# A change to a kernel

A Trainium2 kernel in raw Bass. Each change is traced through the code before it is run; then its result is given, and at the end why.

## The inputs

From the reference program:

~~~python
D_MODEL = 1024
BATCH = 1
SEQ = 256
DEPTH = 1
EPS = 1e-6
ROPE_THETA = 10000.0
Q_BLOCK = 128
A_HEADS = 8
A_HEAD_DIM = 64
A_WIDTH = A_HEADS * A_HEAD_DIM
MOBA_BLOCK = 256
MOBA_TOPK = 3
B_HEADS = 8
B_NOPE = 64
B_ROPE = 32
B_QK = B_NOPE + B_ROPE
B_V = 64
B_Q_RANK = 384
B_KV_RANK = 256
B_WIDTH = B_HEADS * B_V
D_FF = 4 * D_MODEL
IN_SPLITS = (A_WIDTH, A_WIDTH, A_WIDTH, B_Q_RANK, B_KV_RANK, B_ROPE, D_MODEL, D_MODEL)
IN_WIDTH = sum(IN_SPLITS)
kernel_name = "hybrid_gated_moba_mla_block"
_drawn_inputs = setup_inputs
def setup_inputs(seed: int = 0) -> dict:
    key = jax.random.key(seed)
    ks = jax.random.split(key, 15)
    def dense(k, fan_in, shape):
        return jax.random.normal(k, shape, jnp.float32) * fan_in ** -0.5
    def gain(k, shape):
        return 1.0 + 0.02 * jax.random.normal(k, shape, jnp.float32)
    return {
        "x": jax.random.normal(ks[0], (BATCH, SEQ, D_MODEL), jnp.float32),
        "g_mix": gain(ks[1], (DEPTH, D_MODEL)),
        "w_in": dense(ks[2], D_MODEL, (DEPTH, D_MODEL, IN_WIDTH)),
        "b_gate": 0.02 * jax.random.normal(ks[3], (DEPTH, 2, D_MODEL), jnp.float32),
        "g_cq": gain(ks[4], (DEPTH, B_Q_RANK)),
        "w_q_up": dense(ks[5], B_Q_RANK, (DEPTH, B_Q_RANK, B_HEADS * B_QK)),
        "g_ckv": gain(ks[6], (DEPTH, B_KV_RANK)),
        "w_kv_up": dense(ks[7], B_KV_RANK, (DEPTH, B_KV_RANK, B_HEADS * (B_NOPE + B_V))),
        "w_o_a": dense(ks[8], A_WIDTH, (DEPTH, A_WIDTH, D_MODEL)),
        "w_o_b": dense(ks[9], B_WIDTH, (DEPTH, B_WIDTH, D_MODEL)),
        "w_out": dense(ks[10], D_MODEL, (DEPTH, D_MODEL, D_MODEL)),
        "g_mlp": gain(ks[11], (DEPTH, D_MODEL)),
        "w_ff1": dense(ks[12], D_MODEL, (DEPTH, D_MODEL, D_FF)),
        "w_ff2": dense(ks[13], D_FF, (DEPTH, D_FF, D_MODEL)),
        "g_final": gain(ks[14], (D_MODEL,)),
    }
def setup_inputs(seed=0):
    import zlib
    import numpy as np
    out = dict(_drawn_inputs(seed))
    spreads = {}
    factors = {'g_mix': 8.0, 'b_gate': 8.0, 'g_cq': 8.0, 'g_ckv': 8.0, 'g_mlp': 9.054, 'g_final': 8.278}
    for name, (base, spread) in spreads.items():
        noise = np.random.default_rng([zlib.crc32(name.encode()), seed]).standard_normal(out[name].shape)
        drawn = base * np.exp(spread * noise) if base else spread * noise
        out[name] = jnp.asarray(drawn.astype(out[name].dtype))
    for name, factor in factors.items():
        out[name] = (out[name] * factor).astype(out[name].dtype)
    return out
~~~

## The kernel

This version passes the check below. Parts that the changes do not touch are left out, as marked.

~~~python
from contextlib import ExitStack
import numpy as np
import concourse.bass as bass
from concourse import mybir
F32 = mybir.dt.float32
F32R = mybir.dt.float32r
BF16 = mybir.dt.bfloat16
ALU = mybir.AluOpType
ACT = mybir.ActivationFunctionType
AX_X = mybir.AxisListType.X
P = 128
SEQ, D = 256, 1024
TT = SEQ // P
KT = D // P
# ... lines 15 to 18 left out
Q_RANK, KV_RANK = 384, 256
# ... lines 20 to 26 left out
QUART = 256
HALF = 512
COL_QA, COL_KA, COL_VA = 0, A_WIDTH, 2 * A_WIDTH
COL_CQ = 3 * A_WIDTH
COL_CKV = COL_CQ + Q_RANK
CKV_W = KV_RANK + B_ROPE
COL_GATE = COL_CKV + CKV_W
CQ, CKV, KA, QA, VA, QB0, QB1, KVB0, KVB1, GATE0 = range(10)
NGATE = 2 * D // HALF
CHUNKS = GATE0 + NGATE
SHAPE = {CQ: (Q_RANK, KT), CKV: (CKV_W, KT), KA: (HALF, KT), QA: (HALF, KT), VA: (HALF, KT),
         QB0: (4 * B_QK, 3), QB1: (4 * B_QK, 3), KVB0: (HALF, 2), KVB1: (HALF, 2)}
SHAPE.update({GATE0 + n: (HALF, KT) for n in range(NGATE)})
SLOTS = 4
SLOT_W = 2048
UNITS_OF = {}
_u = 0
for _c in range(CHUNKS):
    _n = 2 if SHAPE[_c][1] == KT else 1
    UNITS_OF[_c] = (_u, _n, SHAPE[_c][1] // _n)
    _u += _n
U_GATE = UNITS_OF[GATE0][0]
U_WO = _u
U_OUT = U_WO + 4
U_FF = U_OUT + 4
FF_CHUNKS = D_FF // HALF
UNITS = U_FF + 4 * FF_CHUNKS
AHEAD = SLOTS - 1
GROUPS = [(path, t, range(h + odd, h + (8 >> t), 2)) for path in range(2) for t in range(TT)
          for h in range(0, 8, 8 >> t) for odd in range(2)]
NG = len(GROUPS)
PAIRS = NG // 2
SCORE_SLOT = (3, 8, 12, 16, 21, 25)
TURN_SLOT = (7, 11, 15, 20, 24, 28)
VALUE_SLOT = (8, 12, 16, 21, 25, 29)
S_BANK = 4
O_GROUP = [max(g for g in range(NG) if GROUPS[g][:2] == (path, t)) for path in range(2) for t in range(TT)]
T_BANK = (6, 4)
O_BANK = 7
QK_BANK = (7, 4, 5, 6)
# ... lines 67 to 78 stand in the diff
LEFTS = 7 * P
B11, T1, B21, B22, T3, T2, T4 = range(7)
P1, P2, P3, P4, P5, P6, P7 = 5, 2, 1, 6, 0, 3, 7
PRODUCTS = ((P1, A11, B11), (P4, A22, T4), (P7, S3, T3), (P5, S1, T1), (P2, A12, B21), (P6, S2, T2), (P3, S4, B22))
FAST = FF_CHUNKS - 1
def rope_tables(dim):
    half = dim // 2
    inv = np.power(np.float32(ROPE_THETA), -np.arange(half, dtype=np.float32) / np.float32(half))
    ang = np.arange(SEQ, dtype=np.float32)[:, None] * inv.astype(np.float32)[None, :]
    cos, sin = np.cos(ang).astype(np.float32), np.sin(ang).astype(np.float32)
    c = np.concatenate([cos, cos], axis=1).reshape(TT, P, dim).transpose(1, 0, 2)
    s = np.concatenate([-sin, sin], axis=1).reshape(TT, P, dim).transpose(1, 0, 2)
    return np.ascontiguousarray(np.stack([c, s], axis=1))
def hybrid_block(nc, x, g_mix, w_in, b_gate, g_cq, w_q_up, g_ckv, w_kv_up, w_o_a, w_o_b, w_out,
                 g_mlp, w_ff1, w_ff2, g_final, rope_a, rope_b, out):
    x_v = x[0].rearrange("(t p) d -> p t d", p=P)
    out_v = out[0].rearrange("(t p) d -> p t d", p=P)
    w_in_v = w_in[0].rearrange("(k p) n -> p k n", p=P)
    w_q_v = w_q_up[0].rearrange("(k p) n -> p k n", p=P)
    w_kv_v = w_kv_up[0].rearrange("(k p) n -> p k n", p=P)
    w_o_v = [w_o_a[0].rearrange("(k p) n -> p k n", p=P), w_o_b[0].rearrange("(k p) n -> p k n", p=P)]
    w_out_v = w_out[0].rearrange("(k p) n -> p k n", p=P)
    w1_v = w_ff1[0].rearrange("(k p) n -> p k n", p=P)
    with ExitStack() as ctx:
        def sb(name, shape, dt):
            return ctx.enter_context(nc.sbuf_tensor(name, shape, dt))
        def sem(name):
            return ctx.enter_context(nc.semaphore(name))
        raw = sb("raw", [P, SLOTS, SLOT_W], F32)
        whi = sb("whi", [P, SLOTS, SLOT_W], F32R)
        wlo = sb("wlo", [P, SLOTS, SLOT_W], F32R)
        xs = sb("xs", [P, TT, D], F32)
        xT_hi = sb("xT_hi", [P, KT, SEQ], F32R)
        xT_lo = sb("xT_lo", [P, KT, SEQ], F32R)
        lat_hi = sb("lat_hi", [P, 8, SEQ], F32R)
        lat_lo = sb("lat_lo", [P, 8, SEQ], F32R)
        qkT_b = sb("qkT_b", [P, 2, 8, SEQ], F32)
# ... lines 116 to 135 left out
        with ExitStack() as mixer:
            gates = mixer.enter_context(nc.sbuf_tensor("gates", [P, TT, 2 * D], F32))
            v_a = mixer.enter_context(nc.sbuf_tensor("v_a", [P, TT, A_WIDTH], F32))
            v_b = mixer.enter_context(nc.sbuf_tensor("v_b", [P, TT, B_HEADS * B_V], F32))
            qkT_a = mixer.enter_context(nc.sbuf_tensor("qkT_a", [P, 2, 4, SEQ], F32))
        t3_raw = sb("t3_raw", [P, 2, HALF], F32)
        t24_raw = sb("t24_raw", [P, 2, HALF], F32)
        t_hi = sb("t_hi", [P, 2, 3 * HALF], F32R)
        t_lo = sb("t_lo", [P, 2, 3 * HALF], F32R)
        ps = ctx.enter_context(nc.psum_tensor("ps", [P, 8, HALF], F32))
        N_MIX, N_CQ, N_CKV, N_MLP, N_FIN = 0, 2, 4, 6, 8
        R_QA, R_QB = 10, 12
        SSQ_MLP, SSQ_FIN = 6, 10
        cq_rows = gates[:, 1, 0:TT * Q_RANK].rearrange("p (t n) -> p t n", t=TT)
        ckv_rows = gates[:, 1, TT * Q_RANK:TT * (Q_RANK + KV_RANK)].rearrange("p (t n) -> p t n", t=TT)
        g_mlp_row = qkT_b[:, 1, 0:4, :].rearrange("p a b -> p (a b)")
        g_fin_row = qkT_b[:, 1, 4:8, :].rearrange("p a b -> p (a b)")
        oT_hi = lat_hi[:, :, :].rearrange("p (path k) s -> p path k s", path=2)
        oT_lo = lat_lo[:, :, :].rearrange("p (path k) s -> p path k s", path=2)
        t3_hi, t3_lo = ([t[:, p, 0:HALF] for p in range(2)] for t in (t_hi, t_lo))
        t24_hi, t24_lo = ([t[:, p, HALF:3 * HALF] for p in range(2)] for t in (t_hi, t_lo))
        left_hi_of = [lat_hi[:, 4 - 4 * p:8 - 4 * p, :].rearrange("p a b -> p (a b)") for p in range(2)]
        left_lo_of = [lat_lo[:, 4 - 4 * p:8 - 4 * p, :].rearrange("p a b -> p (a b)") for p in range(2)]
        left_raw = [rows[:, 2 * p:2 * p + 2, :].rearrange("p a b -> p (a b)") for p in range(2)]
        p1_copy, v_sum, q_sum = t3_raw[:, 0, :], t3_raw[:, 1, :], t24_raw[:, 0, :]
        final_rows = qkT_b[:, 0, :, :].rearrange("p (t a) b -> p t (a b)", t=TT)
        x_landed = [sem(f"x_landed{t}") for t in range(TT)]
        gmix_landed = sem("gmix_landed")
        glat_landed = sem("glat_landed")
        gains_turned = sem("gains_turned")
        gcol_ready = sem("gcol_ready")
        warm_ready = sem("warm_ready")
        tab_landed = sem("tab_landed")
        bias_landed = sem("bias_landed")
        grow_landed = sem("grow_landed")
        k_landed = [sem(f"k_landed{k}") for k in range(3)]
        k_high = sem("k_high")
        k_low = sem("k_low")
        first_landed = sem("first_landed")
        raw_landed = [sem(f"raw_landed{s}") for s in range(SLOTS)]
        out_stored = sem("out_stored")
        zeroed = sem("zeroed")
        const_ready = sem("const_ready")
        whi_ready = sem("whi_ready")
        wlo_ready = sem("wlo_ready")
        chunk_half = sem("chunk_half")
        w2_used = sem("w2_used")
        x_turned = sem("x_turned")
        xT_hi_done = sem("xT_hi_done")
        xT_lo_done = sem("xT_lo_done")
        chunk_done = sem("chunk_done")
        act_read = sem("act_read")
        ssq_done = sem("ssq_done")
        var_done = sem("var_done")
        rstd_done = sem("rstd_done")
        lat_rows = sem("lat_rows")
        latT = sem("latT")
        latT_hi = sem("latT_hi")
        latT_lo = sem("latT_lo")
        rope_part = sem("rope_part")
        rows_dve = sem("rows_dve")
        rows_act = sem("rows_act")
        krope_done = sem("krope_done")
        qk_turned = sem("qk_turned")
        qkT_ready = sem("qkT_ready")
        scored = sem("scored")
        masked = sem("masked")
        max_ready = sem("max_ready")
        p_ready = sem("p_ready")
        p_turned = sem("p_turned")
        pT_ready = sem("pT_ready")
        pv_done = sem("pv_done")
        rrow_ready = sem("rrow_ready")
# ... lines 209 to 281 left out
        def unit_source(u):
            for c in range(CHUNKS):
                first, n, kts = UNITS_OF[c]
                if first <= u < first + n:
# ... lines 286 to 290 left out
                    col = {CQ: COL_CQ, CKV: COL_CKV, KA: COL_KA, QA: COL_QA, VA: COL_VA}.get(
                        c, COL_GATE + (c - GATE0) * HALF)
                    return w_in_v[:, k0:k0 + kts, col:col + w]
# ... lines 294 to 305 left out
        def _(sp):
            def load_unit(u):
                s, src = u % SLOTS, unit_source(u)
                dst = raw[:, s, 0:unit_width(u)].rearrange("p (k n) -> p k n", k=src.shape[1])
                if u >= SLOTS:
                    sp.wait_ge(wlo_ready, 2 * (u - SLOTS) + 2)
                sp.dma_start(dst, src).then_inc(raw_landed[s], 16)
            def load_first(u, k0, k1, landed):
                src = unit_source(u)
                dst = raw[:, u, 0:unit_width(u)].rearrange("p (k n) -> p k n", k=src.shape[1])
                sp.dma_start(dst[:, k0:k1, :], src[:, k0:k1, :]).then_inc(landed, 16)
            def load_x(t):
                sp.dma_start(xs[:, t, :], x_v[:, t, :]).then_inc(x_landed[t], 16)
            def ff_slot(j):
                return raw[:, (U_FF + j) % SLOTS, :]
            def load_w1(c, p):
                if c == 1:
                    sp.wait_ge(wlo_ready, 2 * (U_FF + p) + 2)
                else:
                    sp.wait_ge(w1_lo, 2 * (2 * (c - 2) + p) + 2)
                cols = c * HALF + p * 256
                sp.dma_start(ff_slot(p).rearrange("p (k n) -> p k n", k=KT),
                             w1_v[:, :, cols:cols + 256]).then_inc(raw_landed[(U_FF + p) % SLOTS], 16)
            def w2_rows(c, p):
                f = c * HALF + p * 256
                return w_ff2[0, f:f + 256, :].rearrange("(f p) n -> p f n", p=P)
            def load_w2(c, p):
                if c == 1:
                    sp.wait_ge(wlo_ready, 2 * (U_FF + 2 + p) + 2)
                elif c > 1:
                    sp.wait_ge(w2_lo, 4 * (2 * (c - 2) + p) + 4)
                sp.dma_start(ff_slot(2 + p).rearrange("p (f n) -> p f n", f=2),
                             w2_rows(c, p)).then_inc(raw_landed[(U_FF + 2 + p) % SLOTS], 16)
                if 1 <= c < FAST:
                    sp.dma_start(t3_raw[:, p, :], w2_rows(c, p)[:, 0, HALF:D]).then_inc(t3_landed[p], 16)
# ... lines 341 to 349 stand in the diff
                load_unit(u)
            for p in range(2):
                sp.wait_ge(wlo_ready, 2 * (U_FF + p - SLOTS) + 2)
                sp.dma_start(ff_slot(p).rearrange("p (k n) -> p k n", k=4),
                             w1_v[:, 4 * p:4 * p + 4, 0:HALF]).then_inc(raw_landed[(U_FF + p) % SLOTS], 16)
            for p in range(2):
                sp.wait_ge(wlo_ready, 2 * (U_FF + 2 + p - SLOTS) + 2)
                load_w2(0, p)
            load_w1(1, 0)
            load_w1(1, 1)
            load_w2(1, 0)
            for c in range(1, FAST):
                load_w1(c + 1, 0)
                load_w2(c, 1)
                load_w1(c + 1, 1)
                load_w2(c + 1, 0)
            load_w2(FAST, 1)
            for n in range(2):
                sp.wait_ge(fin_rows_act, n + 1)
                sp.dma_start(out_v[:, 0, n * HALF:(n + 1) * HALF],
                             final_rows[:, 0, n * HALF:(n + 1) * HALF]).then_inc(out_stored, 16)
            for n in range(2):
                cols = slice(HALF + n * QUART, HALF + (n + 1) * QUART)
                sp.wait_ge(fin_rows, n + 1)
                sp.dma_start(out_v[:, 1, cols], final_rows[:, 1, cols]).then_inc(out_stored, 16)
            sp.wait_ge(out_stored, 16 * (TT + 2))
            sp.wait_ge(out_stored_act, 16)
        @block.gpsimd
        def _(pool):
            pool.memset(ident[:, :], 0.0).then_inc(zeroed, 1)
            pool.memset(ident_h[:, :], 0.0).then_inc(zeroed, 1)
            pool.memset(causal[:, :], 0.0).then_inc(zeroed, 1)
            pool.memset(neg_half[:, :], -0.5).then_inc(zeroed, 1)
# ... lines 383 to 412 left out
            inverse_root(ssq[:, N_CQ:N_CQ + TT], N_CQ, TT, Q_RANK)
# ... lines 414 to 423 left out
            def sum_blocks(c, p):
# ... lines 425 to 427 left out
                pool.dma_start(raw[:, s, HALF:2 * HALF], rows_of[:, 0, 0:HALF], accum_op=ALU.add)\
# ... lines 429 to 457 left out
        def _(act):
            def copy(dst, src, scale=1.0):
                return nc.scalar.activation(dst, src, ACT.Copy, scale=scale)
            def high(u, h):
                s, w = u % SLOTS, unit_width(u) // 2
                if u == 1:
                    act.wait_ge((first_landed, raw_landed[1])[h], 16)
                elif h == 0:
                    act.wait_ge(raw_landed[s], 16 * (u // SLOTS + 1))
                    if u >= SLOTS:
                        act.wait_ge(*used(u - SLOTS))
                copy(whi[:, s, h * w:(h + 1) * w], raw[:, s, h * w:(h + 1) * w]).then_inc(whi_ready, 1)
            def high_unit(u):
                high(u, 0)
                high(u, 1)
            def squares(src, n, col, junk):
                nc.scalar.activation(junk, src, ACT.Square, accum_out=ssq[:, col:col + 1]).then_inc(ssq_done, 1)
# ... lines 475 to 477 left out
            def qkT_copy(e):
                act.wait_ge(qk_turned, e + 1)
                bank = QK_BANK[e % 4]
                src = ps[:, bank, :].rearrange("p (b s) -> p b s", b=4)
                if e < 4:
                    which, t = 1 - e // 2, e % 2
                    copy(qkT_a[:, which, :, t * P:(t + 1) * P], src).then_inc(qkT_ready, 1)
                else:
                    which, c, t = (e - 4) // 4, (e - 4) % 4 // 2, e % 2
                    copy(qkT_b[0:B_QK, which, 4 * c:4 * c + 4, t * P:(t + 1) * P],
                         src[0:B_QK, :, :]).then_inc(qkT_ready, 1)
            def up_rows(c, t):
                src = chunk(c, t).rearrange("p (h n) -> p h n", h=4)
                slot = 2 * ((c - QB0) % 2) + t
                dst = rows[:, slot, 0:4 * B_QK].rearrange("p (h n) -> p h n", h=4)
                if c >= KVB0:
                    act.wait_ge(qk_turned, 4 + 2 * (c - KVB0) + t + 1)
                    act.wait_ge(rstd_done, RSTD_CKV)
                    r = rstd[:, N_CKV + t:N_CKV + t + 1]
                    h = 4 * (c - KVB0)
                    copy(v_b[:, t, h * B_V:(h + 4) * B_V].rearrange("p (h n) -> p h n", h=4),
                         src[:, :, B_NOPE:B_NOPE + B_V], r)
                else:
                    act.wait_ge(qk_turned, 2 * (c - QB0) + t + 1)
                    act.wait_ge(rstd_done, RSTD_QB)
                    r = rstd[:, R_QB + t:R_QB + t + 1]
                copy(dst[:, :, 0:B_NOPE], src[:, :, 0:B_NOPE], r).then_inc(rows_act, 1)
            def up_both(c):
                up_rows(c, 0)
                up_rows(c, 1)
            act.dma_start(grow[:, :], g_mix[0].rearrange("(k p) -> k p", p=P)).then_inc(gmix_landed, 16)
            act.wait_ge(zeroed, 4)
            nc.scalar.activation(rrow[:, 0, 0:TT], neg_half[:, :], ACT.Exp)
            act.wait_ge(gains_turned, 1)
# ... lines 512 to 547 stand in the diff
                squares(xs[:, t, :], D, N_MIX + t, rows[:, 2 * t:2 * t + 2, :].rearrange("p a b -> p (a b)"))
                high_unit(2 + t)
            high_unit(4)
            act.wait_ge(rstd_done, RSTD_MIX)
            for t in range(TT):
                copy(cq_rows[:, t, :], chunk(CQ, t), rstd[:, N_MIX + t:N_MIX + t + 1]).then_inc(lat_rows, 1)
            act.wait_ge(lat_rows, 2)
            for t in range(TT):
                squares(cq_rows[:, t, :], Q_RANK, N_CQ + t, prob[:, 2 + t, 0:Q_RANK])
            high_unit(5)
            high_unit(6)
            for t in range(TT):
                copy(ckv_rows[:, t, :], chunk(CKV, t)[:, 0:KV_RANK],
                     rstd[:, N_MIX + t:N_MIX + t + 1]).then_inc(lat_rows, 1)
            act.wait_ge(lat_rows, 4)
            for t in range(TT):
                squares(ckv_rows[:, t, :], KV_RANK, N_CKV + t, prob[:, 2 + t, 0:KV_RANK])
            high_unit(7)
            act.wait_ge(gains_turned, 2)
            copy(gcol[:, KT:KT + 5], ps[:, GLAT_BANK, 0:5]).then_inc(gcol_ready, 1)
            act.wait_ge(gcol_ready, 2)
            for k in range(5):
                if k % 2 == 0:
                    act.wait_ge(latT, k // 2 + 1)
                copy(lat_hi[:, k, :], ps[:, 4 + k // 2, (k % 2) * SEQ:(k % 2 + 1) * SEQ],
                     gcol[:, KT + k:KT + k + 1]).then_inc(latT_hi, 1)
            high_unit(8)
            high_unit(9)
            high_unit(10)
            qkT_copy(0)
            qkT_copy(1)
            high_unit(11)
            high_unit(12)
            qkT_copy(2)
            qkT_copy(3)
            for t in range(TT):
                copy(v_a[:, t, :], chunk(VA, t), rstd[:, N_MIX + t:N_MIX + t + 1]).then_inc(act_read, 1)
# ... lines 585 to 595 left out
            def exps(g):
# ... lines 597 to 601 left out
                for i, h in enumerate(heads):
                    cols = slice(i * keys, (i + 1) * keys)
# ... lines 604 to 613 left out
            def oT_high(j):
                path, t = divmod(j, 2)
                act.wait_ge(pv_done, O_GROUP[j] + 1)
                copy(oT_hi[:, path, :, t * P:(t + 1) * P],
                     ps[:, O_BANK, :].rearrange("p (b s) -> p b s", b=4)).then_inc(oT_hi_done, 1)
            def pT_copy(g):
# ... lines 620 to 622 left out
                copy(prob[:, 2 + g % 2, :], ps[:, T_BANK[g % 2], :]).then_inc(pT_ready, 1)
# ... lines 624 to 626 left out
            high(U_GATE + AHEAD, 0)
            qkT_copy(10)
            qkT_copy(11)
            high(U_GATE + AHEAD, 1)
            for pair in range(PAIRS):
                if 2 * pair - 1 in O_GROUP:
                    oT_high(O_GROUP.index(2 * pair - 1))
                exps(2 * pair)
                exps(2 * pair + 1)
                high(U_GATE + AHEAD + 1 + pair, 0)
                pT_copy(2 * pair)
                pT_copy(2 * pair + 1)
                high(U_GATE + AHEAD + 1 + pair, 1)
# ... lines 640 to 645 left out
            def turned_high(j, done, ready, t, half, scale=1.0):
                act.wait_ge(done, j + 1)
                copy(xT_hi[:, 4 * half:4 * half + 4, t * P:(t + 1) * P],
# ... lines 649 to 658 left out
            def res_squares(i, done, col):
                act.wait_ge(done, i + 1)
                t, n = divmod(i, 2)
                squares(xs[:, t, n * HALF:(n + 1) * HALF], HALF, col + i, prob[:, i, :])
            res_squares(0, res_done, SSQ_MLP)
            res_squares(1, res_done, SSQ_MLP)
            high(30, 0)
            turned_high(0, h_turned, hT_hi, 0, 0)
            turned_high(1, h_turned, hT_hi, 0, 1)
            high(30, 1)
            high(31, 0)
            res_squares(2, res_done, SSQ_MLP)
            high(31, 1)
# ... lines 672 to 682 left out
            def high_w1(c, p):
                s, w = ff_landed(c, p), SLOT_W // 2
                act.wait_ge(u_done, c * 2 + p - 1)
                for h in range(2):
                    copy(whi[:, s, h * w:(h + 1) * w], raw[:, s, h * w:(h + 1) * w]).then_inc(w1_hi, 1)
            def high_blocks(c, p):
                s, w = ff_landed(c, 2 + p), SLOT_W // 2
                act.wait_ge(w2_used, c * 2 + p - 1)
                copy(whi[:, s, w:], raw[:, s, w:]).then_inc(w2_hi, 1)
                act.wait_ge(t1_summed[p], c * 16)
                copy(whi[:, s, 0:w], raw[:, s, 0:w]).then_inc(w2_hi, 1)
            def high_t24(c, p):
                act.wait_ge(t24_ready, c * 2 + p - 1)
                copy(t24_hi[p], t24_raw[:, :, :].rearrange("p a b -> p (a b)")).then_inc(w2_hi, 1)
            def high_t3(c, p):
                act.wait_ge(t3_summed[p], c * 16)
                copy(t3_hi[p], t3_raw[:, p, :]).then_inc(w2_hi, 1)
            def high_last(p):
                s, w = ff_landed(FAST, 2 + p), SLOT_W // 2
                act.wait_ge(w2_used, FAST * 2 + p - 1)
                for h in range(2):
                    copy(whi[:, s, h * w:(h + 1) * w], raw[:, s, h * w:(h + 1) * w]).then_inc(last_hi, 1)
# ... lines 705 to 709 left out
            def lefts_high(c, p):
                act.wait_ge(w2_used, c * 2 + p - 1)
                act.wait_ge(s_part, c * 6 + 3 * p - 3)
                copy(left_hi_of[p][:, 0:LEFTS], left_raw[p][:, 0:LEFTS]).then_inc(left_hi, 1)
            def u_high(p):
                act.wait_ge(u_sq, FAST * 2 + p + 1)
                act.wait_ge(w2_used, FAST * 2 + p - 1)
                copy(left_hi_of[p][:, HALF:], left_raw[p][:, HALF:]).then_inc(uT_hi_done, 1)
# ... lines 718 to 739 left out
            high(U_FF + 3, 0)
            act.wait_ge(u_turned, 1)
            copy(lat_hi[:, 0:4, 0:P], ps[:, 6, :].rearrange("p (b s) -> p b s", b=4)).then_inc(uT_hi_done, 1)
            high(U_FF + 3, 1)
# ... lines 744 to 747 left out
            copy(lat_hi[:, 0:4, P:2 * P], ps[:, 7, :].rearrange("p (b s) -> p b s", b=4)).then_inc(uT_hi_done, 1)
# ... lines 749 to 759 left out
            copy(p1_copy, ps[:, P1, :]).then_inc(p1_read, 1)
# ... lines 761 to 763 left out
            def final_act(t, n):
# ... lines 765 to 769 left out
                cols = slice(n * HALF, (n + 1) * HALF)
                copy(final_rows[:, t, cols], final_rows[:, t, cols],
# ... lines 772 to 786 left out
        def _(dve):
            def low(u, h):
                s, w = u % SLOTS, unit_width(u) // 2
                dve.wait_ge(whi_ready, 2 * u + h + 1)
                nc.vector.tensor_tensor(wlo[:, s, h * w:(h + 1) * w], raw[:, s, h * w:(h + 1) * w],
                                        whi[:, s, h * w:(h + 1) * w].bitcast(F32),
# ... lines 793 to 804 left out
                shape = dict(h=heads)
                a = tmp_a.rearrange("p (h n) -> p h n", **shape)
                b = tmp_b.rearrange("p (h n) -> p h n", **shape)
                cos, sin = bcast(tab[:, 0, t, :], heads), bcast(tab[:, 1, t, :], heads)
                nc.vector.scalar_tensor_tensor(out=a, in0=src, scalar=r, in1=cos, op0=ALU.mult, op1=ALU.mult)
                nc.vector.scalar_tensor_tensor(out=b[:, :, 0:half], in0=src[:, :, half:dim], scalar=r,
                                               in1=sin[:, :, 0:half], op0=ALU.mult, op1=ALU.mult)
                nc.vector.scalar_tensor_tensor(out=b[:, :, half:dim], in0=src[:, :, 0:half], scalar=r,
                                               in1=sin[:, :, half:dim], op0=ALU.mult,
                                               op1=ALU.mult).then_inc(rope_part, 1)
                n_rot[0] += 1
                dve.wait_ge(rope_part, n_rot[0])
                nc.vector.tensor_tensor(dst, a, b, ALU.add).then_inc(done, 1)
            def rotate_a(c):
                for t in range(TT):
                    src = chunk(c, t).rearrange("p (h n) -> p h n", h=A_HEADS)
                    col = (N_MIX if c == KA else R_QA) + t
                    slot = 2 * (c - KA) + t
                    rotate(src, rows[:, slot, :].rearrange("p (h n) -> p h n", h=A_HEADS), tab_a, t,
                           rstd[:, col:col + 1], A_HEADS, A_DIM, prob[:, 0, :],
                           prob[:, 1, :], rows_dve, slot)
            def rotate_qb(c):
                for t in range(TT):
                    src = chunk(c, t).rearrange("p (h n) -> p h n", h=4)[:, :, B_NOPE:B_QK]
                    slot = 2 * (c - QB0) + t
                    dve.wait_ge(rows_act, slot + 1)
                    dst = rows[:, slot, 0:4 * B_QK].rearrange("p (h n) -> p h n", h=4)[:, :, B_NOPE:B_QK]
                    rotate(src, dst, tab_b, t, rstd[:, R_QB + t:R_QB + t + 1], 4, B_ROPE,
                           prob[:, 0, 0:4 * B_ROPE], prob[:, 1, 0:4 * B_ROPE], rows_dve, 4 + slot)
            def spread_kb(c):
                for t in range(TT):
                    slot = 2 * (c - KVB0) + t
                    dve.wait_ge(qk_turned, 4 + slot + 1)
# ... lines 838 to 873 stand in the diff
            low(1, 1)
            x_low_both(6)
            x_low_both(7)
            for u in range(2, 7):
                low_unit(u)
            dve.wait_ge(tab_landed, 32)
            dve.wait_ge(rstd_done, RSTD_MIX)
            for t in range(TT):
                dve.wait_ge(lat_rows, 3 + t)
                rotate(chunk(CKV, t)[:, KV_RANK:CKV_W].rearrange("p (h n) -> p h n", h=1),
                       k_rope[:, t:t + 1, :], tab_b, t, rstd[:, N_MIX + t:N_MIX + t + 1], 1, B_ROPE,
                       k_tmp[:, 0, :], k_tmp[:, 1, :], krope_done, t)
            low_unit(7)
            dve.wait_ge(gcol_ready, 2)
            for k in range(5):
                dve.wait_ge(latT_hi, min(k // 2 * 2 + 2, 5))
                nc.vector.scalar_tensor_tensor(out=lat_lo[:, k, :],
                                               in0=ps[:, 4 + k // 2, (k % 2) * SEQ:(k % 2 + 1) * SEQ],
                                               scalar=gcol[:, KT + k:KT + k + 1],
                                               in1=lat_hi[:, k, :].bitcast(F32),
                                               op0=ALU.mult, op1=ALU.subtract).then_inc(latT_lo, 1)
            low_unit(8)
            rotate_a(KA)
            low_unit(9)
            low_unit(10)
            dve.wait_ge(rstd_done, RSTD_QA)
            rotate_a(QA)
            low_unit(11)
            low_unit(12)
            low_unit(13)
            dve.wait_ge(rstd_done, RSTD_QB)
            rotate_qb(QB0)
            low_unit(14)
# ... lines 907 to 920 left out
            def p_scale(g):
                path, t, heads = GROUPS[g]
                keys, n = P * (t + 1), len(heads)
                of = slice(heads[0], heads[-1] + 1, 2)
# ... lines 925 to 946 left out
            for pair in range(PAIRS):
                row_max(2 * pair)
                row_max(2 * pair + 1)
                if 2 * pair - 1 in O_GROUP:
                    oT_low(O_GROUP.index(2 * pair - 1))
# ... lines 952 to 977 left out
            def turned_low(j, hi_done, ready, t, half, scale):
                dve.wait_ge(hi_done, j + 1)
                nc.vector.scalar_tensor_tensor(out=xT_lo[:, 4 * half:4 * half + 4, t * P:(t + 1) * P],
                                               in0=ps[:, 4 + j, :].rearrange("p (b s) -> p b s", b=4),
                                               scalar=scale,
                                               in1=xT_hi[:, 4 * half:4 * half + 4, t * P:(t + 1) * P].bitcast(F32),
# ... lines 984 to 1029 left out
            def low_w1(c, p, halves=(0, 1)):
                s, w = (U_FF + p) % SLOTS, SLOT_W // 2
                for h in halves:
                    dve.wait_ge(w1_hi, c * 4 + 2 * p + h - 3)
                    nc.vector.tensor_tensor(wlo[:, s, h * w:(h + 1) * w], raw[:, s, h * w:(h + 1) * w],
                                            whi[:, s, h * w:(h + 1) * w].bitcast(F32),
                                            ALU.subtract).then_inc(w1_lo, 1)
            def block_sums(c, p, first=False):
                s = (U_FF + 2 + p) % SLOTS
                b12, b21, b22 = (raw[:, s, b * HALF:(b + 1) * HALF] for b in (T1, B21, B22))
# ... lines 1040 to 1046 left out
            def low_blocks(c, p, n):
                s, w = (U_FF + 2 + p) % SLOTS, SLOT_W // 2
                dve.wait_ge(w2_hi, n + 1)
                nc.vector.tensor_tensor(wlo[:, s, w:], raw[:, s, w:], whi[:, s, w:].bitcast(F32),
                                        ALU.subtract).then_inc(w2_lo, 1)
                dve.wait_ge(w2_hi, n + 2)
                nc.vector.tensor_tensor(wlo[:, s, 0:w], raw[:, s, 0:w], whi[:, s, 0:w].bitcast(F32),
# ... lines 1054 to 1064 left out
            def low_last(p):
                s, w = (U_FF + 2 + p) % SLOTS, SLOT_W // 2
                for h in range(2):
                    dve.wait_ge(last_hi, 2 * p + h + 1)
                    nc.vector.tensor_tensor(wlo[:, s, h * w:(h + 1) * w], raw[:, s, h * w:(h + 1) * w],
                                            whi[:, s, h * w:(h + 1) * w].bitcast(F32),
# ... lines 1071 to 1175 left out
            def gain(n):
                cols = slice(n * HALF, (n + 1) * HALF)
# ... lines 1178 to 1205 left out
            for n in range(2):
                cols = slice(HALF + n * QUART, HALF + (n + 1) * QUART)
# ... lines 1208 to 1211 left out
        def _(pe):
# ... lines 1213 to 1216 left out
            def turn(bank, srcs, width, done):
                for b, src in enumerate(srcs):
                    m = nc.tensor.transpose(ps[0:width, bank, b * P:(b + 1) * P], src, ident[:, :])
# ... lines 1220 to 1222 left out
            def proj(c, k, row_blocks=range(TT)):
# ... lines 1224 to 1236 left out
                up = QB0 <= c <= KVB1
                a_hi, a_lo, k0 = (lat_hi, lat_lo, 0 if c < KVB0 else 3) if up else (xT_hi, xT_lo, 0)
                for t in row_blocks:
                    m = product(ps[:, 2 * (c % 2) + t, 0:w],
                                a_hi[:, k0 + k, t * P:(t + 1) * P], a_lo[:, k0 + k, t * P:(t + 1) * P],
                                whi[:, u % SLOTS, k % kts * w:(k % kts + 1) * w],
                                wlo[:, u % SLOTS, k % kts * w:(k % kts + 1) * w],
                                k == 0, k == kn - 1)
                    if k == kn - 1:
                        m.then_inc(chunk_done, 1)
                if k % kts == kts - 1 and k < kn - 1 and TT - 1 in row_blocks:
                    m.then_inc(chunk_half, 1)
            def proj_all(c, start=0, end=None):
                for k in range(start, SHAPE[c][1] if end is None else end):
                    proj(c, k)
            def turn_qk(e):
                slot = e % 4
                pe.wait_ge(rows_dve, e + 1)
                if e >= 4:
                    pe.wait_ge(rows_act, e - 4 + 1)
                    pe.wait_ge(qkT_ready, e - 3)
                    turn(QK_BANK[e % 4], blocks(rows[:, slot, 0:4 * B_QK], B_QK), B_QK, qk_turned)
                else:
                    turn(QK_BANK[e % 4], blocks(rows[:, slot, :]), P, qk_turned)
            def turn_latents():
                pe.wait_ge(lat_rows, 4)
                tiles = [cq_rows[:, :, k * P:(k + 1) * P] for k in range(3)] + \
                        [ckv_rows[:, :, k * P:(k + 1) * P] for k in range(2)]
                turn(4, [tiles[k][:, t, :] for k in (0, 1) for t in range(TT)], P, latT)
                turn(5, [tiles[k][:, t, :] for k in (2, 3) for t in range(TT)], P, latT)
                turn(6, [tiles[k][:, t, :] for k in (4,) for t in range(TT)], P, latT)
            pe.wait_ge(warm_ready, 1)
            for _ in range(WARM_UP):
# ... lines 1270 to 1278 stand in the diff
                    for t in range(TT):
# ... lines 1280 to 1286 stand in the diff
            nc.tensor.transpose(ps[:, G_BANK, 0:KT], grow[:, :], ident[0:KT, 0:KT]).then_inc(gains_turned, 1)
            pe.wait_ge(x_landed[0], 16)
            for k in range(4):
# ... lines 1290 to 1311 stand in the diff
            pe.wait_ge(glat_landed, 32)
            nc.tensor.transpose(ps[:, GLAT_BANK, 0:5], grow_lat[:, :], ident[0:5, 0:5]).then_inc(gains_turned, 1)
            turn_latents()
            proj_all(KA, 6)
            proj_all(QA, 0, 6)
            pe.wait_ge(latT_lo, 2)
            turn_qk(0)
            turn_qk(1)
            proj_all(QA, 6)
            proj_all(VA, 0, 6)
            pe.wait_ge(latT_lo, 5)
            turn_qk(2)
            turn_qk(3)
            proj_all(VA, 6)
            proj_all(QB0)
            proj_all(QB1)
            turn_qk(4)
            turn_qk(5)
            proj_all(KVB0)
            turn_qk(6)
            turn_qk(7)
            proj_all(KVB1)
            def scores(pair):
                path, t, _ = GROUPS[2 * pair]
                keys = P * (t + 1)
                heads = [h for both in zip(GROUPS[2 * pair][2], GROUPS[2 * pair + 1][2]) for h in both]
                if pair == 0:
                    pe.wait_ge(qkT_ready, 11)
                else:
                    pe.wait_ge(pT_ready, 2 * pair)
                if pair == NG // 4:
                    pe.wait_ge(qkT_ready, 12)
                for i, h in enumerate(heads):
# ... lines 1345 to 1359 left out
            def values(pair):
# ... lines 1361 to 1366 left out
                if 2 * pair - 1 in O_GROUP:
                    pe.wait_ge(oT_lo_done, O_GROUP.index(2 * pair - 1) + 1)
# ... lines 1369 to 1378 left out
            for slot in range(NGATE * KT):
# ... lines 1380 to 1382 left out
                if slot in SCORE_SLOT:
                    scores(SCORE_SLOT.index(slot))
                if slot in VALUE_SLOT:
                    values(VALUE_SLOT.index(slot))
                if slot in TURN_SLOT:
                    g = 2 * TURN_SLOT.index(slot)
# ... lines 1389 to 1391 left out
            def mixer_out(i):
                t, n = divmod(i, 2)
                for path in range(2):
# ... lines 1395 to 1405 left out
                    for k in range(4):
                        m = product(ps[:, Y_BANK[i] + path, :], oT_hi[:, path, k, t * P:(t + 1) * P],
                                    oT_lo[:, path, k, t * P:(t + 1) * P],
                                    whi[:, u % SLOTS, k * HALF:(k + 1) * HALF],
# ... lines 1410 to 1416 left out
            def out_proj(i, k0, k1):
                t, n = divmod(i, 2)
                for k in range(k0, k1):
# ... lines 1420 to 1422 left out
                    m = product(ps[:, ROW_BANK[i], :], xT_hi[:, k, t * P:(t + 1) * P], xT_lo[:, k, t * P:(t + 1) * P],
                                whi[:, u % SLOTS, k % 4 * HALF:(k % 4 + 1) * HALF],
# ... lines 1425 to 1449 left out
            def mlp_in(p):
                s = (U_FF + p) % SLOTS
                four = ps[:, U_BANK, :].rearrange("p (b s) -> p b s", b=4)
                for f, dst in enumerate((four[:, 0:4:3, :], four[:, 1:3, :])):
                    for k in range(KT):
                        w = slice(k * 256 + f * P, k * 256 + (f + 1) * P)
                        h_hi, h_lo = (h[:, k, :].rearrange("p (t s) -> p t s", t=TT) for h in (xT_hi, xT_lo))
                        m = product(dst, whi[:, s, w], wlo[:, s, w], h_hi, h_lo, k == 0, k == KT - 1)
                return m
            def mlp_out_rows(t, p):
                s = (U_FF + 2 + p) % SLOTS
                for f in range(2):
                    a = (slice(None), 2 * p + f, slice(t * P, (t + 1) * P))
                    for n in range(2):
                        w = slice(f * D + n * HALF, f * D + (n + 1) * HALF)
                        m = product(ps[:, ROW_BANK[2 * t + n], :], lat_hi[a], lat_lo[a], whi[:, s, w], wlo[:, s, w],
                                    p == 0 and f == 0, p == 1 and f == 1)
                return m
            def mlp_out_last(t, p, n):
# ... lines 1469 to 1471 left out
                for part in range(1 + halves):
                    for f in range(2):
                        w = slice(f * D + n * HALF, f * D + (n + 1) * HALF)
                        bank, cols = ROW_BANK[2 * t + n], slice(0, HALF)
                        if halves:
                            w = slice(w.start + part * QUART, w.start + (part + 1) * QUART)
                            bank, cols = (bank, U_BANK)[part], slice(0, QUART)
                        b = ((A11, A21), (A12, A22))[f][t]
                        a = slice(b * P, (b + 1) * P)
                        m = product(ps[:, bank, cols], left_hi_of[p][:, a], left_lo_of[p][:, a], whi[:, s, w],
# ... lines 1482 to 1489 left out
            def mlp_products(c, p, first=False, end=False):
# ... lines 1491 to 1493 left out
                for bank, a, b in PRODUCTS:
                    if first and bank in ROW_BANK:
                        pe.wait_ge(rows0_read, ROW_BANK.index(bank) + 1)
                    a = slice(a * P, (a + 1) * P)
                    if b < T3:
                        w = slice(b * HALF, (b + 1) * HALF)
                        b_hi, b_lo = whi[:, s, w], wlo[:, s, w]
                    elif b == T3:
                        b_hi, b_lo = t3_hi[p], t3_lo[p]
                    else:
                        w = slice((b - T2) * HALF, (b - T2 + 1) * HALF)
                        b_hi, b_lo = t24_hi[p][:, w], t24_lo[p][:, w]
                    m = product(ps[:, bank, :], left_hi_of[p][:, a], left_lo_of[p][:, a], b_hi, b_lo, first, end)
                m.then_inc(w2_used, 1)
            def mlp_in_rows(t, k0, k1):
                for k in range(k0, k1):
                    s, w = (U_FF + k // 4) % SLOTS, slice(k % 4 * HALF, (k % 4 + 1) * HALF)
                    if t == 0 and k % 2 == 0:
                        pe.wait_ge(wlo_ready, 2 * U_FF + k // 2 + 1)
                    m = product(ps[:, 4 + t, :], xT_hi[:, k, t * P:(t + 1) * P], xT_lo[:, k, t * P:(t + 1) * P],
                                whi[:, s, w], wlo[:, s, w], k == 0, k == KT - 1)
# ... lines 1515 to 1568 left out
_OUTS = [((1, SEQ, D), "float32")]
# ... lines 1570 to 1586 left out
~~~

## The check

Each version is built for the chip and then run in the instruction-level simulator with its race detector on. The run must end, and the outputs must be finite and agree with the reference within bounds. A version can fail by a data race, a semaphore race, a deadlock, NaN or inf, wrong values, a read of memory that it has not written, or a refusal by the build. The simulator fills memory that was never written with NaN and refuses most reads of bytes that still belong to an earlier tile. The race detector takes semaphore waits and drains, with what follows from them, as order. Queue order serves between TensorE's matmuls and transposes, except in the row-tile case below; on another engine it does not order a compute instruction's write after an earlier compute instruction's read, whatever the distance. It also counts as data races, when nothing orders them, two engines on one PSUM bank and 32-partition quadrant, reads included; two matmuls from different row tiles of one tiling mode into one bank and quadrant; and two Pool instructions in which different Q7 cores both read or both write the same 16 partitions, the cores being counted from each operand's start partition. A wait on an engine's compute instruction covers its earlier compute instructions. Most reads of SBUF or PSUM bytes last written under another tensor's name are refused, padding included.

## Change 1, to the kernel above

~~~diff
--- before.py
+++ after.py
@@ -67,12 +67,13 @@
 Y_BANK = (2, 0, 2, 0)
 RSTD_COLS = 24
 WARM_UP = 29
-REWARM = 12
-G_BANK = 3
+REWARM = 8
+G_BANK = 1
 GLAT_BANK = 7
 TURNED = tuple((t, k) for t in range(TT) for k in range(4))
-LOWERED = ((0, 0), (0, 1), (1, 0), (1, 1), (0, 2), (1, 2), (0, 3), (1, 3))
-X_BANK = {(0, 0): 4, (0, 1): 5, (1, 0): 6, (1, 1): 7, (0, 2): 2, (0, 3): 2, (1, 2): 3, (1, 3): 3}
+X_BANK = {(0, 0): 4, (0, 1): 5, (0, 2): 2, (0, 3): 3, (1, 0): 6, (1, 1): 7, (1, 2): 4, (1, 3): 4}
+X_COL = {(1, 3): P}
+BOTH_BANK = {4: 5, 6: 2}
 ROW_BANK = (2, 3, 0, 1)
 U_BANK = 4
 S3, S1, S2, S4, A11, A12, A22, A21 = range(8)
@@ -341,9 +342,9 @@
             load_x(0)
             load_first(0, 0, 1, k_landed[0])
             load_first(0, 1, 2, k_landed[1])
-            load_x(1)
             load_first(0, 2, 3, k_landed[2])
             load_first(0, 3, 4, raw_landed[0])
+            load_x(1)
             load_first(1, 0, 2, first_landed)
             load_first(1, 2, 4, raw_landed[1])
             for u in range(2, U_FF):
@@ -512,36 +513,30 @@
             copy(gcol[:, 0:KT], ps[:, G_BANK, 0:KT]).then_inc(gcol_ready, 1)
             act.wait_ge(gcol_ready, 1)
             def x_high(t, k):
-                act.wait_ge(x_turned, TURNED.index((t, k if k < 2 else 3)) + 1)
-                col = k // 2 * (k % 2) * P
+                act.wait_ge(x_turned, TURNED.index((t, 3 if t and k == 2 else k)) + 1)
+                col = X_COL.get((t, k), 0)
                 copy(xT_hi[:, k, t * P:(t + 1) * P], ps[:, X_BANK[t, k], col:col + P],
                      gcol[:, k:k + 1]).then_inc(xT_hi_done, 1)
             def x_high_both(k):
                 act.wait_ge(x_turned, len(TURNED) + k // 2 - 1)
-                copy(xT_hi[:, k, :], ps[:, 2 + k // 2, k % 2 * SEQ:(k % 2 + 1) * SEQ],
+                copy(xT_hi[:, k, :], ps[:, BOTH_BANK[k // 2 * 2], k % 2 * SEQ:(k % 2 + 1) * SEQ],
                      gcol[:, k:k + 1]).then_inc(xT_hi_done, 1)
             def first_high(k):
                 w = slice(k * Q_RANK, (k + 1) * Q_RANK)
                 act.wait_ge((k_landed + [raw_landed[0]])[k], 16)
                 copy(whi[:, 0, w], raw[:, 0, w]).then_inc(k_high if k < 2 else whi_ready, 1)
             x_high(0, 0)
-            first_high(0)
-            x_high(0, 1)
-            first_high(1)
-            x_high(0, 2)
-            x_high(0, 3)
-            x_high(1, 0)
-            x_high(1, 1)
-            first_high(2)
-            x_high(1, 2)
-            x_high(1, 3)
-            first_high(3)
+            for k in range(1, 4):
+                x_high(0, k)
+                first_high(k)
+            for k in range(4):
+                x_high(1, k)
+            high(1, 0)
             x_high_both(4)
             x_high_both(5)
-            high(1, 0)
+            high(1, 1)
             x_high_both(6)
             x_high_both(7)
-            high(1, 1)
             for t in range(TT):
                 act.wait_ge(x_landed[t], 16)
             for t in range(TT):
@@ -838,36 +833,33 @@
                     dst = rows[:, slot, 0:4 * B_QK].rearrange("p (h n) -> p h n", h=4)[:, :, B_NOPE:B_QK]
                     nc.vector.tensor_copy(dst, bcast(k_rope[:, t, :], 4)).then_inc(rows_dve, 1)
             nc.vector.memset(warm[:, :], 0.0).then_inc(warm_ready, 1)
-            dve.wait_ge(gcol_ready, 1)
             def split_low(k, rows_of, src, hi_done):
                 dve.wait_ge(xT_hi_done, hi_done)
                 nc.vector.scalar_tensor_tensor(out=xT_lo[:, k, rows_of], in0=src, scalar=gcol[:, k:k + 1],
                                                in1=xT_hi[:, k, rows_of].bitcast(F32),
                                                op0=ALU.mult, op1=ALU.subtract).then_inc(xT_lo_done, 1)
             def x_low(t, k):
-                col = k // 2 * (k % 2) * P
+                col = X_COL.get((t, k), 0)
                 split_low(k, slice(t * P, (t + 1) * P), ps[:, X_BANK[t, k], col:col + P],
-                          TURNED.index((t, k if k < 2 else 3)) + 1)
+                          TURNED.index((t, 3 if t and k == 2 else k)) + 1)
             def x_low_both(k):
-                split_low(k, slice(0, SEQ), ps[:, 2 + k // 2, k % 2 * SEQ:(k % 2 + 1) * SEQ],
+                split_low(k, slice(0, SEQ), ps[:, BOTH_BANK[k // 2 * 2], k % 2 * SEQ:(k % 2 + 1) * SEQ],
                           len(TURNED) + k // 2 * 2 - 2)
             def first_low(k):
                 w = slice(k * Q_RANK, (k + 1) * Q_RANK)
                 dve.wait_ge(k_high if k < 2 else whi_ready, k % 2 + 1)
                 nc.vector.tensor_tensor(wlo[:, 0, w], raw[:, 0, w], whi[:, 0, w].bitcast(F32),
                                         ALU.subtract).then_inc(k_low if k < 2 else wlo_ready, 1)
+            dve.wait_ge(k_landed[0], 16)
+            nc.vector.tensor_copy(whi[:, 0, 0:Q_RANK], raw[:, 0, 0:Q_RANK]).then_inc(k_high, 1)
+            first_low(0)
+            dve.wait_ge(gcol_ready, 1)
             x_low(0, 0)
-            first_low(0)
-            x_low(0, 1)
-            first_low(1)
-            x_low(1, 0)
-            x_low(1, 1)
-            first_low(2)
-            x_low(0, 2)
-            x_low(1, 2)
-            first_low(3)
-            x_low(0, 3)
-            x_low(1, 3)
+            for k in range(1, 4):
+                x_low(0, k)
+                first_low(k)
+            for k in range(4):
+                x_low(1, k)
             low(1, 0)
             x_low_both(4)
             x_low_both(5)
@@ -1270,9 +1262,9 @@
                 nc.tensor.matmul(ps[:, 0, 0:P], warm[:, :], warm[:, :], start=True, stop=True)
             def turn_x(t, k):
                 if k < 4:
-                    bank, col = X_BANK[t, k], k // 2 * (k % 2) * P
+                    bank, col = X_BANK[t, k], X_COL.get((t, k), 0)
                 else:
-                    bank, col = 2 + k // 2, k % 2 * SEQ + t * P
+                    bank, col = BOTH_BANK[k // 2 * 2], k % 2 * SEQ + t * P
                 return nc.tensor.transpose(ps[:, bank, col:col + P], xs[:, t, k * P:(k + 1) * P], ident[:, :])
             def turn_both(k0):
                 for k in (k0, k0 + 1):
@@ -1280,7 +1272,7 @@
                         m = turn_x(t, k)
                 m.then_inc(x_turned, 1)
             def first_rows(t, k):
-                pe.wait_ge(xT_lo_done, LOWERED.index((t, k)) + 1)
+                pe.wait_ge(xT_lo_done, TURNED.index((t, k)) + 1)
                 proj(CQ, k, (t,))
             pe.wait_ge(const_ready, 3)
             pe.wait_ge(gmix_landed, 16)
@@ -1290,22 +1282,20 @@
                 turn_x(0, k).then_inc(x_turned, 1)
             for _ in range(REWARM):
                 nc.tensor.matmul(ps[:, 0, 0:P], warm[:, :], warm[:, :], start=True, stop=True)
-            first_rows(0, 0)
+            for k in range(3):
+                first_rows(0, k)
             pe.wait_ge(x_landed[1], 16)
-            pe.wait_ge(gcol_ready, 1)
             for k in range(4):
                 turn_x(1, k).then_inc(x_turned, 1)
-            first_rows(0, 1)
+            first_rows(0, 3)
+            turn_both(4)
             first_rows(1, 0)
-            turn_both(4)
             first_rows(1, 1)
-            first_rows(0, 2)
+            turn_both(6)
             first_rows(1, 2)
-            turn_both(6)
-            first_rows(0, 3)
             first_rows(1, 3)
             for k in range(4, KT):
-                pe.wait_ge(xT_lo_done, len(LOWERED) + k - 3)
+                pe.wait_ge(xT_lo_done, len(TURNED) + k - 3)
                 proj(CQ, k)
             proj_all(CKV)
             proj_all(KA, 0, 6)
~~~

### Trace

1. The diff, hunk by hunk.
   - Constants: `REWARM` goes from 12 to 8 and `G_BANK` from 3 to 1. `X_BANK` is remapped, `X_COL` and `BOTH_BANK` are new, and `LOWERED` goes.
   - Sync queue: `load_x(1)` moves behind the four loads of unit 0.
   - Scalar queue: the `x_high` wait index and column change, `x_high_both` uses `BOTH_BANK`, `first_high(0)` is gone, and the order is now t=0, then t=1, then both.
   - Vector queue: `x_low` and `x_low_both` change alike. A `tensor_copy` into `whi[:, 0, 0:Q_RANK]` with `.then_inc(k_high, 1)` is added. `first_low(0)` moves ahead of `dve.wait_ge(gcol_ready, 1)`.
   - Tensor queue: `turn_x` takes new banks, `first_rows` waits by `TURNED`, `pe.wait_ge(gcol_ready, 1)` goes, and rows and turns are reordered.

2. `G_BANK = 1`: the gains are transposed into bank 1, and Scalar reads them with `copy(gcol[:, 0:KT], ps[:, G_BANK, 0:KT])`. CQ is chunk 0, so `2 * (c % 2) + t` gives bank 0 for t=0 and bank 1 for t=1. Can `first_rows(1, 0)` overwrite bank 1 while Scalar still reads it, now that the wait on `gcol_ready` is removed? The Tensor queue first runs `first_rows(0, 0)`, which waits `xT_lo_done >= 1`. That increment comes from Vector's `x_low(0, 0)`, which follows `dve.wait_ge(gcol_ready, 1)`. The order carries through, so this closes. `REWARM` writes bank 0 only.

3. Indices. `TURNED` is (0,0)..(0,3),(1,0)..(1,3), so the index is 4t+k. Tensor issues the turns in that order, Scalar's `x_high` calls run (0,0), (0,1..3), (1,0..3), and Vector's `x_low` calls do the same. The counts of `x_turned`, `xT_hi_done` and `xT_lo_done` therefore all match index + 1, up to 8.

4. Bank 4 holds (0,0), then (1,2) at column 0 and (1,3) at column 128. Does the turn of (1,2) overwrite unread data? Before it, Tensor ran `first_rows(0, 2)`, which waits `xT_lo_done >= 3`. `x_low(0, 0)` is finished by then, and it had waited for `xT_hi_done >= 1`, so both readers are done.
   The two later tiles share a bank between engines. `x_high(1, 2)` waits `x_turned >= 8` through `3 if t and k == 2 else k`, so Tensor has finished writing the bank. `x_low(1, 2)` waits `xT_hi_done >= 8`, so Scalar has left the bank. The other (t,k) tiles each have a bank that no other live tile uses at that time.

5. `turn_both(4)` writes bank 5, formerly (0,1). It follows `first_rows(0, 3)`, which waits `xT_lo_done >= 4`, so that tile is read out. `turn_both(6)` writes bank 2, formerly (0,2), and the same wait covers it. `x_high_both(4)` waits 8+2-1 = 9 and `x_high_both(6)` waits 10, matching the ninth and tenth increments of `x_turned`. `x_low_both(4)` waits `xT_hi_done >= 10` and k=6 waits 12, each after Scalar has read both halves. The k loop from 4 waits 9 to 12. CKV then writes banks 2 and 3 after 12, so bank 2 is free; bank 3, tile (0,3), was done at 4.

6. Does the new order deadlock? Tensor's `first_rows(0, 2)` needs `x_low(0, 2)`, which sits behind `first_low(1)`, which needs Scalar's `first_high(1)`, which needs `x_turned >= 2` and `k_landed[1]`. All of these were issued earlier. Vector's `x_low(1, 0)` sits behind `first_low(3)`, hence behind `raw_landed[0]`, a load with no wait on compute. No cycle appears. The `whi_ready` counts are `first_high(2)` = 1, `first_high(3)` = 2 and `high(1, 0)` = 3, while `low(1, 0)` waits 2·1+0+1 = 3. These agree.
   In `proj`, the lines that wait for the weights are left out, so no finding rests on them. The chunk half is counted only for k=3 with t=1, issued after t=0's k=3.

7. The added Vector copy: `nc.vector.tensor_copy(whi[:, 0, 0:Q_RANK], raw[:, 0, 0:Q_RANK])` follows `dve.wait_ge(k_landed[0], 16)`, so its source is written. SBUF to SBUF is legal for Vector, and the F32R output is a dtype that Vector already writes in `wlo`.

8. Who increments `k_high` now? Vector's copy does so once for k=0. Scalar's `first_high(1)` does so once for k=1, through `then_inc(k_high if k < 2 else whi_ready, 1)`. Formerly both increments came from Scalar in order, so value 1 meant k=0. Now `first_low(0)` does `dve.wait_ge(k_high, 0 % 2 + 1)`, a wait for 1. Can Scalar's increment meet it?
   Scalar's path to `first_high(1)` is `zeroed`, `gains_turned`, `gcol_ready`, `x_turned >= 1`, `x_turned >= 2` and `k_landed[1] >= 16`. The turns of t=0 wait on constants, `gmix_landed` and `x_landed[0]`. The only Vector event in that chain visible in print is `warm_ready`, from the memset before the copy. Nothing in it follows Vector's copy or its wait.
   The loads of k=0 and k=1 have separate semaphores. Scalar's copy for k=1 and Vector's copy for k=0 each wait for their own load, and nothing orders the one copy after the other.

9. Consequence: if Scalar's copy for k=1 completes first, `k_high` is 1 before Vector's copy has completed. `first_low(0)` then passes its wait and reads `whi[:, 0, 0:384]` right behind the copy that writes it. The Trainium skill's Vector page warns that, on this engine, a read after a write with no semaphore wait between may see stale data. So the wait is needed, and two unordered increments can satisfy it.
   Even on a schedule where Vector's increment comes first, Scalar's increment remains unordered with the wait for 1. Does anything later order it? `first_high(1)` waits on nothing that `first_low(0)` increments: `k_low` goes to consumers of the weights, and `xT_lo_done` is waited on by Tensor only after the four t=0 turns that Scalar needs. The suspicion stands.

10. The wait for 2 in `first_low(1)` is sound by itself, since it needs both increments. `k_low` is incremented by Vector alone, so that count is clean.

11. Weighing. The bank remap, the turn counts and the removed gain wait all close, and no deadlock is found. The fault is `k_high`: it has two producers on different engines, and the wait for 1 can be met by either. This is structural and holds on every schedule. The unordered read of `whi` follows only when Scalar wins. On likely timing the values would be right, because Vector's copy starts as soon as its load lands, but a race detector judges order rather than luck. The forecast is a semaphore race on `k_high` at `first_low(0)`.

Verdict before the run: it fails with a semaphore race (chance of passing: 8 in 100).

### Result

The version failed with a semaphore race.

~~~text
SemaphoreRace: Activation (I-330) increments semaphore 113:k_high from 1 to 2 and is not ordered after DVE (I-938)'s wait for it >= 1, which can be met by DVE (I-936) (incremented it to 1) and also by this update: on hardware the wait may pass after either.
~~~

## Trying a fix

Step 8 found it: I-936 is Vector's `tensor_copy`, I-938 the wait in `first_low(0)`, and I-330 Scalar's `first_high(1)`. A repair must order I-330 after I-936's increment; Scalar waiting for `k_high` at 1 does so without a new semaphore or altered counts.

~~~diff
--- before.py
+++ after.py
@@ -525,4 +525,6 @@
                 w = slice(k * Q_RANK, (k + 1) * Q_RANK)
                 act.wait_ge((k_landed + [raw_landed[0]])[k], 16)
+                if k == 1:
+                    act.wait_ge(k_high, 1)
                 copy(whi[:, 0, w], raw[:, 0, w]).then_inc(k_high if k < 2 else whi_ready, 1)
             x_high(0, 0)
~~~

Scalar's increment to 2 now follows Vector's increment to 1, the one that the wait in `first_low(0)` counts, so it can no longer meet that wait. Vector's copy needs only `k_landed[0]` after the memset, so no cycle arises. `whi_ready` still has Scalar as its one printed producer. What remains is a second fault behind the first, most likely in the left-out waits of `proj`; the printed bank reuse and counts close. Chance of passing: 88 in 100.

The patched version passed the check.

The run confirms that the added wait removes the race and that no other fault shows in the simulator; the patched version was not run on a chip. The patch cures the fault. It gives up one overlap: Scalar's copy of part 1 can no longer start before Vector's copy of part 0 has finished. A wait there for `k_low` at 1 would also order the increment, but behind `first_low(0)` as well. Nor must a repair add an order, as the try put it: with a semaphore of its own for Vector's copy, the wait in `first_low(0)` could be met by that copy alone.

## Why change 1 failed

The deciding rule is that an increment that the wait did not count, but that could meet it in place of one it counted, must be ordered after the wait or after the increments it counted; of these two orders the message names only the first. Before the change, Scalar's in-order queue supplied the second.

A chip could be harmed when Scalar finishes first: the wait passes early, and `wlo` could be computed from stale `whi`. Such an order was not run, but nothing in print rules it out.

The trace in hindsight. Step 8 decided it: in print, nothing on Scalar's path to its increment follows Vector's copy or its wait. That holds, and so does step 9's finding that `first_low(0)` needs its wait. Step 9 asked for an order after the wait; an order after Vector's increment suffices too, and the patched version supplies that one. The message settles the doubt in step 9: Vector's increment came first, yet the race was reported. Step 6 left the weight waits in `proj` open because those lines are not printed, and step 8 relied on what is visible in print, since the increments of `const_ready` are left out. The pass of the patched version supports the closings of steps 2 to 6 in the simulator. No second fault was named.

To carry over. When one producer of a counting semaphore moves to another engine, recheck every wait below the full count: if an increment that the wait did not count could meet it in place of one it counted, and is ordered neither after that wait nor after the increments it counted, the count no longer says which part is ready.
